# A change to a kernel

A Trainium2 kernel in Tile. Each change is traced through the code before it is run; then its result is given, and at the end why.

## The inputs

From the reference program:

~~~python
D_MODEL = 1024
BATCH = 1
SEQ = 512
DEPTH = 2
DEC_BATCH = 8
DEC_SEQ = 1
PAST_LEN = 2048
PAGE_SIZE = 128
N_META = 16
N_A_LAYERS = DEPTH // 2
N_B_LAYERS = DEPTH - N_A_LAYERS
SSM_EXPAND = 2
D_INNER = SSM_EXPAND * D_MODEL
SSM_HEAD_DIM = 64
SSM_HEADS = D_INNER // SSM_HEAD_DIM
SSM_GROUPS = 4
SSM_HEADS_PER_GROUP = SSM_HEADS // SSM_GROUPS
SSM_STATE = 128
D_CONV = 4
CONV_DIM = D_INNER + 2 * SSM_GROUPS * SSM_STATE
IN_PROJ_DIM = 2 * D_INNER + 2 * SSM_GROUPS * SSM_STATE + SSM_HEADS
SSD_CHUNK = 128
DIFF_HEADS = 8
DIFF_QK_DIM = 64
DIFF_V_DIM = 2 * DIFF_QK_DIM
ROT_DIM = DIFF_QK_DIM // 4
ROPE_THETA = 500000.0
Q_BLOCK = 128
D_FF = ((8 * D_MODEL + 3 * 256 - 1) // (3 * 256)) * 256
DEEPNORM_ALPHA = (2 * DEPTH) ** 0.25
DEEPNORM_BETA = (8 * DEPTH) ** -0.25
NORM_EPS = 1e-5
kernel_name = "yoco_mamba2_diffattn_decoder_step"
~~~

The reference program's inputs, by name, type and shape:

~~~text
x_prompt: float32 [1, 512, 1024]
x_sample: float32 [8, 1, 1024]
cache_k: float32 [160, 128, 8, 2, 64]
cache_v: float32 [160, 128, 8, 128]
state_ssm: float32 [1, 8, 32, 64, 128]
state_conv: float32 [1, 8, 3, 3072]
page_table: int32 [8, 16]
meta_tokens: float32 [16, 1024]
a_w_in: float32 [1, 1024, 5152]
a_conv_w: float32 [1, 4, 3072]
a_conv_b: float32 [1, 3072]
a_dt_bias: float32 [1, 32]
a_A_log: float32 [1, 32]
a_D: float32 [1, 32]
a_norm_w: float32 [1, 2048]
a_w_out: float32 [1, 2048, 1024]
kv_w_k: float32 [1024, 1024]
kv_w_v: float32 [1024, 1024]
b_w_q: float32 [1, 1024, 1024]
b_lambda: float32 [1, 4, 64]
b_subln_w: float32 [1, 128]
b_w_o: float32 [1, 1024, 1024]
ffn_w_gate: float32 [2, 1024, 2816]
ffn_w_up: float32 [2, 1024, 2816]
ffn_w_down: float32 [2, 2816, 1024]
ln_mix_w: float32 [2, 1024]
ln_mix_b: float32 [2, 1024]
ln_ffn_w: float32 [2, 1024]
ln_ffn_b: float32 [2, 1024]
~~~

## The kernel

This version passes the check below. Parts that the changes do not touch are left out, as marked.

~~~python
import heapq
import math
from contextlib import ExitStack
import numpy as np
import concourse.bass as bass
import concourse.tile as tile
from concourse import mybir
F32 = mybir.dt.float32
F32R = mybir.dt.float32r
BF16 = mybir.dt.bfloat16
I32 = mybir.dt.int32
AF = mybir.ActivationFunctionType
ALU = mybir.AluOpType
AX = mybir.AxisListType.X
PSUM = bass.MemoryType.PSUM
DRAM = bass.MemoryType.DRAM
P = 128
T = 536
NPR = 528
NB = 8
HM = ((0, 268), (268, 268))
FW, FH = ((16, 512),), ((16, 256), (272, 256))
HL = ((16, 260), (276, 260))
HK = ((0, 272), (272, 264))
HQ = ((16, 256), (272, 264))
ALPHA = 4.0 ** 0.25
EPS = 1e-5
LNW = 268
NE = 24
MSP = 15
ES0 = 24
KACT = (6, 7)
AHEAD = {'ln': 200, 'head': 0, 'ssd_group': 300, 'dec_softmax': 0, 'decode': 300, 'conv': 0, 'dec_ssm': -100}
QP, QL = 1.5, 1.0
SWAP = list(range(8, 16)) + list(range(8)) + list(range(16, 32))
Y = (3.0, 4.5, 1.5, 0.2, 2.0)
XBC = [m for g in range(4) for m in (32 + g, 36 + g, *range(16 + 4 * g, 20 + 4 * g))]
LAM0 = 0.8 - 0.6 * math.exp(-0.3)
CH = ((0, 16), (16, 128), (144, 128), (272, 128), (400, 128))
def bc(ap, axis, n):
    a = [list(x) for x in ap.ap]
    a.insert(axis, [0, n])
    return bass.AP(tensor=ap.tensor, offset=ap.offset, ap=a)
class Sched:
    def __init__(self):
        self.t = 0.0
        self.heap = []
        self.n = 0
        self.done = set()
        self.busy = False
    def spawn(self, gen, delay=0.0):
        self.n += 1
        heapq.heappush(self.heap, (self.t + delay, self.n, gen))
        return gen
# ... lines 55 to 70 left out
    def pump(self):
        if self.busy:
            return
        self.busy = True
        while self.heap and self.heap[0][0] <= self.t:
            self._step()
        self.busy = False
    def finish(self, gen):
        assert not self.busy
        self.busy = True
        while id(gen) not in self.done:
            self.t = max(self.t, self.heap[0][0])
            self._step()
        self.busy = False
class Kernel:
    def __init__(self, tc, ins, outs):
        self.tc, self.nc = tc, tc.nc
        self.i, self.o = ins, outs
        self.S = Sched()
        self.S.tc = tc
    def mmr(self, out, l, r, start, stop):
        self.S.t += max(r.free_size(), 256) / 2400.0
        return self.nc.tensor.matmul(out, lhsT=l, rhs=r, start=start, stop=stop)
    def mmf(self, out, l, r, start=True, stop=True, share=1):
        self.S.t += max(4 * r.free_size() / 2400.0, 0.21) / share
        return self.nc.tensor.matmul(out, lhsT=l, rhs=r, start=start, stop=stop)
    def tr(self, out, in_, n):
        self.S.t += 0.11
        return self.nc.tensor.transpose(out, in_, self.ident[:n, :n])
    def ps(self, tag):
        return self.pp.tile([P, 512], F32, tag=tag, name="ps_" + tag)
    def gps(self):
        t = self.ps("g%d" % (self.gi % self.gn))
        self.gi += 1
        return t
    def wplan(self):
        i = self.i
        q = []
        def add(name, m, k0, k1):
            q.append((name, m, k0, k1))
        add("w_dt", 0, 0, 8)
        for m in XBC + list(range(16)):
            add("w_in", m, 0, 8)
        def groups(*gs):
            for g in gs:
                for name, m, parts in g:
                    for k0, k1 in parts:
                        add(name, m, k0, k1)
# ... lines 119 to 140 left out
    def wensure(self, load, split):
        nc = self.nc
        while self.wload < min(load, len(self.wq)):
# ... lines 144 to 146 left out
            raw = self.wpool.tile([P, 8, P], F32, tag="raw", name="raw", bufs=3)
# ... lines 148 to 155 left out
        while self.wsplit < min(split, len(self.wq)):
            raw, n, mw = self.wt[self.wsplit]
            hi = self.wpool.tile([P, 8, P], F32R, tag="whi", name="whi", bufs=4)
            lo = self.wpool.tile([P, 8, P], F32R, tag="wlo", name="wlo", bufs=4)
# ... lines 160 to 165 left out
    def lo_engine(self):
        if self.phase == "attn":
            return self.nc.gpsimd
        return self.nc.vector
    def wget(self, n):
        i = self.wnext
        self.wnext += n
        self.wensure(i + n, i + n)
        out = [self.wt.pop(i + j) for j in range(n)]
        return out
    def wahead(self, n):
        self.wensure(self.wnext + max(n, 3), self.wnext + n)
    def unit(self, ps, chunks, xk, cols, m=P):
        c0, n = cols
        k = 0
        tot = sum(c[2] for c in chunks)
        for hi, lo, kc, mw in chunks:
            for j in range(kc):
# ... lines 184 to 186 left out
                self.mmr(ps[:m, :n], hi[:, j, :mw], xl, False, False)
                self.mmr(ps[:m, :n], lo[:, j, :mw], xh, False, k == tot - 1)
                k += 1
                if j % 2 == 1:
                    self.S.pump()
        self.S.pump()
    def split(self, hi, lo, x):
        self.nc.scalar.copy(hi, x)
        self.nc.vector.tensor_tensor(out=lo, in0=x, in1=hi.bitcast(F32), op=ALU.subtract)
    def ln_shift(self, m, tv, c0, n):
        V, A = self.nc.vector, self.nc.scalar
        kv = self.stat[0][:, c0:c0 + n]
        if m == 0:
            pk = self.ps(self.lnps[0])
            self.mmf(pk[:, :n], self.ones, tv)
            A.activation(kv, pk[:, :n], AF.Copy, scale=1.0 / P)
        V.tensor_tensor(out=tv, in0=tv, in1=kv, op=ALU.subtract)
    def ln_sum(self, m, tv, c0, n, fast, sq=None):
        V, A, G = self.nc.vector, self.nc.scalar, self.nc.gpsimd
        sv, qv = (x[:, c0:c0 + n] for x in self.stat[1:])
        E = V if fast else G
# ... lines 208 to 210 left out
        else:
            own = sq is not None
            sq = sq if own else self.scr(n)
            A.activation(sq, tv, AF.Square)
            (V if fast == 2 else G).tensor_tensor(out=sv, in0=sv, in1=tv, op=ALU.add)
            (V if own else E).tensor_tensor(out=qv, in0=qv, in1=sq, op=ALU.add)
    def ln(self, t3, s2, q2, li, n, hilo=None, xf_out=None, after=None):
        nc = self.nc
        V, A, G = nc.vector, nc.scalar, nc.gpsimd
# ... lines 220 to 223 left out
        md = self.sp.tile([P, 260], F32, tag="ln_md", name="ln_md")[:, :n]
        rs = self.sp.tile([P, 260], F32, tag="ln_rs", name="ln_rs")[:, :n]
        mdi = A.activation(md, pm[:, :n], AF.Copy, scale=1.0 / 1024)
        A.activation(rs, pm[:, :n], AF.Square, scale=1.0 / 1024)
        V.scalar_tensor_tensor(out=rs, in0=pv[:, :n], scalar=1.0 / 1024, in1=rs, op0=ALU.mult, op1=ALU.subtract)
        V.tensor_scalar(out=rs, in0=rs, scalar1=0.0, scalar2=None, op0=ALU.max)
        self.rsqrt(rs, rs, 1.0, mdi)
        for k in range(8):
            if k % 2 == 0:
                t2 = t3[:, k:k + 2, :]
                (G if k >= 4 and n > NE and not self.tight(li) else V).tensor_tensor(
                    out=t2, in0=t2, in1=bc(md, 1, 2), op=ALU.subtract)
                V.tensor_tensor(out=t2, in0=t2, in1=bc(rs, 1, 2), op=ALU.mult)
            w, b = self.lnw[:, li, k:k + 1], self.lnb[:, li, k:k + 1]
            if hilo is not None:
                hi, lo = hilo(k)
                A.activation(hi, t3[:, k, :], AF.Identity, bias=b, scale=w)
            if xf_out is not None:
                xf = xf_out(k)
            else:
                xf = self.sp.tile([P, LNW], F32, tag="lx", name="ln_xf", bufs=2)[:, :n]
            if (hilo is None and k % 2 == 0) or (self.tight(li) and k in KACT):
                A.activation(xf, t3[:, k, :], AF.Identity, bias=b, scale=w)
            else:
                E1 = V if self.tight(li) else G
                E1.tensor_scalar(out=xf, in0=t3[:, k, :], scalar1=w, scalar2=b, op0=ALU.mult, op1=ALU.add)
            if hilo is not None:
                (V if k % 2 == 0 or self.tight(li) else G).tensor_tensor(out=lo, in0=xf, in1=hi.bitcast(F32), op=ALU.subtract)
            if after is not None:
                after(k, xf)
    def lnp(self, t, li, c0, n, **kw):
        return self.ln(t[:, :, c0:c0 + n], self.stat[1][:, c0:c0 + n], self.stat[2][:, c0:c0 + n], li, n, **kw)
    def tight(self, li):
        return li in (1,)
    def rsqrt(self, out, in_, scale, after=None):
        A = self.nc.scalar
        p = out.partition_size()
        l = A.activation(out, in_, AF.Ln, bias=self.eps[:p, :], scale=scale)
        e = A.activation(out, out, AF.Exp, scale=-0.5)
        if after is not None:
            self.lastexp = e
            t = A.preload_act_table_set("natural_log_exp_and_others")
            self.order(after, t)
            self.order(t, l)
    def order(self, first, then):
        self.tc.add_manual_dep(then.ins, first.ins.name,
                               mybir.DependencyInfo(mybir.DependencyClass.NoSync, mybir.DependencyReason.DATA),
                               reason="order")
    def build(self):
        nc, tc = self.nc, self.tc
        with ExitStack() as ctx:
            self.cp = ctx.enter_context(tc.tile_pool(name="const", bufs=1))
            self.wpool = ctx.enter_context(tc.tile_pool(name="wts", bufs=1))
            self.rp = ctx.enter_context(tc.tile_pool(name="regions", bufs=1))
            self.dp = ctx.enter_context(tc.tile_pool(name="scratch", bufs=1, space=DRAM))
            self.pp = ctx.enter_context(tc.tile_pool(name="psum", bufs=1, space=PSUM))
# ... lines 280 to 286 left out
            with tc.tile_pool(name="mixer", bufs=1, side="right") as mp:
                self.mp = mp
                self.mixer()
            with tc.tile_pool(name="rest", bufs=1, side="right") as sp:
                self.sp = sp
                self.rest()
    def region(self, tag, shape, dt, name):
        if tag == "dA":
            return self.sp.tile(shape, dt, tag=tag, name=name)
        return self.rp.tile(shape, dt, tag=tag, name=name)
    def four(self, tag, dt, name):
        a = self.region(tag, [P, 3, T], dt, name)
        return [a[:, j, :] for j in range(3)] + [self.region(tag + "x", [P, T], dt, name + "x")]
    def scr(self, n):
        self.wi += 1
        return self.region(("R4ax", "R4bx")[self.wi % 2], [P, T], F32, "sgw")[:, :n]
    def consts(self):
        nc, i = self.nc, self.i
        cp = self.cp
        def load(name, shape, dt=F32):
            t = cp.tile(shape, dt, name="c_" + name, tag="c_" + name)
            self.later.append((t, i[name]))
            return t
        self.later = []
        self.ident = load("ident", [P, P])
        self.ones = cp.tile([P, P], F32, name="ones", tag="ones")
        nc.gpsimd.memset(self.ones, 1.0)
        self.eps = cp.tile([P, 1], F32, name="eps", tag="eps")
# ... lines 315 to 317 left out
    def mixer(self):
        nc, S, i, mp = self.nc, self.S, self.i, self.mp
        V, A, G = nc.vector, nc.scalar, nc.gpsimd
# ... lines 321 to 331 left out
        def load(name, shape, tag=None):
            t = mp.tile(shape, F32, name="m_" + name, tag=tag or "m_" + name)
            nc.sync.dma_start(out=t, in_=i[name])
            return t
# ... lines 336 to 338 left out
        cst = mp.tile([P, 24, 3, 8], F32, name="cst", tag="raw", bufs=2)
# ... lines 340 to 345 left out
        self.cpre = mp.tile([P, 24, 8], F32, name="cpre", tag="cpre")
        tmp = mp.tile([P, 24, 8], F32, name="ctmp", tag="dt_r")
# ... lines 348 to 351 left out
        self.cv = mp.tile([P, 24, 11], F32, name="cv", tag="cv")
        xk = lambda k: (self.xhi[:, k, :], self.xlo[:, k, :])
        ch = self.wget(1)
        self.dtT = mp.tile([32, T], F32, name="dtT", tag="t1", bufs=1)
        self.wahead(2)
        for c0, n in HM:
            ps = self.gps()
            self.unit(ps, ch, xk, (c0, n), m=32)
            A.copy(self.dtT[:, c0:c0 + n], ps[:32, :n])
        self.Bx = self.four("R4a", F32, "Bx")
        self.Cx = self.four("R4b", F32, "Cx")
        self.xs = [self.region("R2", [P, 8, T], F32, "xs0"), self.region("R3", [P, 8, T], F32, "xs1")]
        self.szE = self.region("R6", [P, 8, T], F32, "szE")
        self.sq = self.cp.tile([P, T], F32, name="sumsq", tag="sumsq")
        self.szs = mp.tile([P, 16, 8], F32, name="szs", tag="szs")
        dtg = S.spawn(self.dt_stage(dtb, alb), 1.5)
        ssd, dec = [], []
        for m in XBC:
            ch = self.wget(1)
            self.wahead(2)
            ci = m - 16
            raw = mp.tile([P, T + 3], F32, tag="raw", name="raw", bufs=2)
            G.memset(raw[:, 0:3], 0.0)
            dst = (self.Bx if ci < 20 else self.Cx)[ci % 4] if ci >= 16 else self.xs[ci // 8][:, ci % 8, :]
            for c0, n in HM:
                ps = self.gps()
                self.unit(ps, ch, xk, (c0, n))
                A.copy(raw[:, 3 + c0:3 + c0 + n], ps[:, :n])
                A.activation(dst[:, c0:c0 + n], ps[:, :n], AF.Identity, bias=self.cb[:, ci:ci + 1],
                             scale=self.cw[:, ci, 3:4])
            A.copy(self.cv[:, ci, :], ps[:, 257:268])
            S.spawn(self.conv(ci, raw, dst), 0.3)
            if ci < 16 and ci % 4 == 3:
                S.finish(dtg)
                prev = ssd[-1] if ssd else None
                ssd.append(self.ssd_group(ci // 4, prev))
                S.spawn(ssd[-1], 5.0)
                dec.append(self.dec_ssm(ci // 4, dec[-1] if dec else None))
                S.spawn(dec[-1], 7.0)
        yhi, ylo = {}, {}
        def part(k):
            return yhi[k // 4][k % 4] if k >= 8 else yhi[0][:, k, :], ylo[k // 8][:, k % 8, :]
        def split_y(k):
            y = self.xs[k // 8][:, k % 8, :]
            hi, lo = part(k)
            w = self.nw[:, k:k + 1]
            y, hi, lo = (x[:, 16:NPR] for x in (y, hi, lo))
            A.activation(hi, y, AF.Copy, scale=w)
            V.scalar_tensor_tensor(out=lo, in0=y, scalar=w, in1=hi.bitcast(F32), op0=ALU.mult, op1=ALU.subtract)
        for m in range(16):
# ... lines 402 to 417 left out
            for c0, n in HM:
                ps = self.gps()
                self.unit(ps, ch, xk, (c0, n))
                A.activation(self.szE[:, m % 4, c0:c0 + n], ps[:, :n], AF.Silu)
            if m < 12:
                G.tensor_scalar(out=self.szs[:, m, :], in0=self.szE[:, m % 4, NPR:], scalar1=1.0, scalar2=0.0,
# ... lines 424 to 427 left out
        st = mp.tile([P, 16, 8], F32, name="ssq", tag="dt_r")
# ... lines 429 to 438 left out
        self.y24 = self.cp.tile([P, 16, 32], F32, name="y24", tag="y24")
        G.memset(self.y24, 0.0)
        for r in range(2):
            b8 = slice(8 * r, 8 * r + 8)
            for d, c0, n in ((0, NPR, 8), (8, 0, 16)):
                V.tensor_tensor(out=self.y24[:, b8, d:d + n], in0=self.xs[r][:, :, c0:c0 + n],
# ... lines 445 to 450 left out
        for c0, n in HM:
            ps = self.ps("a")
            self.mmf(ps[:, :n], self.ones, self.sq[:, c0:c0 + n])
            self.rsqrt(self.rrms[:, c0:c0 + n], ps[:, :n], 1.0 / 2048)
    def conv(self, ci, raw, dst):
        V, A, G = self.nc.vector, self.nc.scalar, self.nc.gpsimd
        w = self.cw
        for k in (2, 1, 0):
            V.scalar_tensor_tensor(out=dst[:, :NPR], in0=raw[:, k:k + NPR], scalar=w[:, ci, k:k + 1],
                                   in1=dst[:, :NPR], op0=ALU.mult, op1=ALU.add)
        V.tensor_tensor(out=dst[:, NPR:], in0=dst[:, NPR:], in1=self.cpre[:, ci, :], op=ALU.add)
        yield 4.0
        A.activation(dst, dst, AF.Silu)
    def gate(self, k, n=NPR):
        V, A, G = self.nc.vector, self.nc.scalar, self.nc.gpsimd
        y = self.xs[k // 8][:, k % 8, :n]
        V.tensor_tensor(out=y, in0=y, in1=self.szE[:, k % 4, :n], op=ALU.mult)
        y = y[:, :NPR]
        if k == 0:
            A.activation(self.sq[:, :NPR], y, AF.Square)
        else:
            t = self.mp.tile([P, NPR], F32, tag="t1", name="gsq", bufs=1)
            A.activation(t, y, AF.Square)
            V.tensor_tensor(out=self.sq[:, :NPR], in0=self.sq[:, :NPR], in1=t, op=ALU.add)
    def dt_stage(self, dtb, alb):
        nc, mp = self.nc, self.mp
        V, A = nc.vector, nc.scalar
        pt = self.ps("a")
        self.tr(pt[:16, 0:32], self.dtT[:, 0:16], 32)
        for c in range(1, 5):
            self.tr(pt[:, 32 * c:32 * c + 32], self.dtT[:, CH[c][0]:CH[c][0] + P], 32)
        self.tr(pt[:8, 160:192], self.dtT[:, NPR:T], 32)
        small = lambda nm: mp.tile([P, 6, 32], F32, name=nm, tag="dt_" + nm)
# ... lines 484 to 487 left out
        V.tensor_tensor(out=x[:, 1:5, :], in0=pt[:, 32:160].rearrange("p (c h) -> p c h", h=32), in1=bc(dtb, 1, 4),
                        op=ALU.add)
        A.activation(alb, alb, AF.Exp)
        e, u, r = small("e"), small("u"), small("r")
        V.scalar_tensor_tensor(out=e, in0=x, scalar=-1.0, in1=x, op0=ALU.mult, op1=ALU.min)
        A.activation(e, e, AF.Exp)
        V.tensor_scalar(out=u, in0=e, scalar1=1.0, scalar2=None, op0=ALU.add)
        A.activation(dt, u, AF.Ln)
# ... lines 496 to 504 left out
        self.acs, self.dec = mp.tile([P, 5, 32], F32, name="acs", tag="dt_x"), mp.tile([P, 5, 32], F32, name="dec", tag="dt_e")
# ... lines 506 to 510 left out
        v3 = lambda ap: ap.rearrange("p (c h) -> p c h", h=32)
        A.copy(self.acs[:, 1:5, :], v3(pb[:, 32:160]))
        A.copy(self.acs[:16, 0, :], pb[:16, 0:32])
        A.activation(self.dec[:, 1:5, :], v3(pb[:, 288:416]), AF.Exp)
        A.activation(self.dec[:16, 0, :], pb[:16, 256:288], AF.Exp)
        V.tensor_tensor(out=self.dec[:, 1:5, :], in0=self.dec[:, 1:5, :], in1=self.dt[:, 1:5, :], op=ALU.mult)
        V.tensor_tensor(out=self.dec[:16, 0, :], in0=self.dec[:16, 0, :], in1=self.dt[:16, 0, :], op=ALU.mult)
        acsT = mp.tile([32, NPR], F32, name="acsT", tag="t1", bufs=1)
# ... lines 519 to 524 left out
        self.scr_acs = self.dp.tile([32, NPR], F32, name="scr_acs", tag="scr_acs")
        self.scr_chk = self.dp.tile([4, 8 * NPR], F32, name="scr_chk", tag="scr_chk")
        s = self.scr_chk
        for c0, n in CH:
            nc.sync.dma_start(out=bass.AP(tensor=s.tensor, offset=s.offset + 8 * c0,
                                          ap=[[8 * NPR, 4], [n, 8], [1, n]]), in_=acsT[:, c0:c0 + n])
        nc.sync.dma_start(out=self.scr_acs, in_=acsT)
        self.acsb = self.region("R5", [P, 8 * NPR], F32, "acsb")
        for c in range(5):
            self.load_acs(0, c)
# ... lines 535 to 537 left out
    def load_acs(self, g, c):
        c0, n = CH[c]
        s = self.scr_chk
        self.nc.sync.dma_start(out=self.acsb[:, 8 * c0:8 * c0 + 8 * n], in_=bass.AP(
            tensor=s.tensor, offset=s.offset + 8 * NPR * g + 8 * c0, ap=[[0, P], [1, 8 * n]]))
    def load_E(self, g):
        s = self.scr_acs
        for h2 in range(2):
            self.nc.sync.dma_start(out=self.Eg(g)[64 * h2:64 * h2 + 64], in_=bass.AP(
                tensor=s.tensor, offset=s.offset + (8 * g + h2) * NPR, ap=[[0, 64], [2 * NPR, 4], [1, NPR]]))
    def Eg(self, g):
        return self.szE[:, 0:4, :NPR] if g == 1 else self.szE[:, 4:8, :NPR]
    def ssd_group(self, g, prev):
        nc, mp = self.nc, self.mp
        V, A, G = nc.vector, nc.scalar, nc.gpsimd
        while prev is not None and id(prev) not in self.S.done:
            yield 1.0
        xs = lambda i: self.xs[g // 2][:, 4 * (g % 2) + i, :]
        B, C = self.Bx[g], self.Cx[g]
        if g in (1, 3):
            self.load_E(g + 1 if g == 1 else g)
        yield 3.0
        E = self.Eg(g)
        tot = mp.tile([P, 8, 5], F32, tag="tot", name="tot", bufs=2)
        Sp = None
        v8 = lambda ap: ap.rearrange("p (h d) -> p h d", d=64)
        for c, (c0, n) in enumerate(CH):
            hs = slice(8 * g, 8 * g + 8)
            pa, pb = self.ps("a"), self.ps("b")
            for i in range(4):
                self.tr(pa[:n, P * i:P * i + P], xs(i)[:, c0:c0 + n], P)
            self.tr(pb[:n, P:2 * P], B[:, c0:c0 + n], P)
            self.mmf(pb[:n, :n], B[:, c0:c0 + n], C[:, c0:c0 + n])
            Xdt = mp.tile([P, 512], F32, tag="Xdt", name="Xdt", bufs=1)
            Xde = mp.tile([P, 512], F32, tag="Xde", name="Xde", bufs=1)
            Bt = mp.tile([P, P], F32, tag="Bt", name="Bt", bufs=1)
            CBm = mp.tile([P, P], F32, tag="CBm", name="CBm", bufs=1)
            L = self.acsb[:, 8 * c0:8 * c0 + 8 * n].rearrange("p (h l) -> p h l", l=n)
            A.activation(tot[:, :, c], L[:, :, n - 1], AF.Exp)
            if c == 1:
                A.activation(E[:, :, 16:], E[:, :, 16:], AF.Exp)
            for h in range(8):
                A.activation(L[:n, h, :], L[:n, h, :], AF.Relu, scale=-1.0,
                             bias=self.acs[:n, c, 8 * g + h:8 * g + h + 1])
            A.activation(L[:n, :, :], L[:n, :, :], AF.Exp, scale=-1.0)
            A.copy(Bt[:n, :], pb[:n, P:2 * P])
            V.tensor_tensor(out=v8(Xdt[:n, :]), in0=v8(pa[:n, :]), in1=bc(self.dt[:n, c, hs], 2, 64), op=ALU.mult)
            V.tensor_tensor(out=CBm[:n, :n], in0=pb[:n, :n], in1=self.tri[:n, :n], op=ALU.mult)
            V.tensor_tensor(out=v8(Xde[:n, :]), in0=v8(pa[:n, :]), in1=bc(self.dec[:n, c, hs], 2, 64), op=ALU.mult)
            yield 2.0
            V.tensor_tensor(out=L[:n, :, :], in0=L[:n, :, :], in1=bc(CBm[:n, :n], 1, 8), op=ALU.mult)
            Sn = mp.tile([P, 512], F32, tag="S", name="S", bufs=2)
            if c > 0:
                V.tensor_tensor(out=v8(Sn), in0=v8(Sp), in1=bc(tot[:, :, c], 2, 64), op=ALU.mult)
            yield 2.0
            yd = self.ps("c").rearrange("p (i l) -> p i l", l=P)
# ... lines 594 to 612 left out
                self.load_acs(g + 1, c - 1)
            yield 1.0
        if g < 3:
            self.load_acs(g + 1, 4)
        for i in range(4):
            x = xs(i)[:, :NPR]
            V.scalar_tensor_tensor(out=x, in0=x, scalar=self.Dc[:, 4 * g + i:4 * g + i + 1], in1=E[:, i, :],
                                   op0=ALU.mult, op1=ALU.add)
        nc.sync.dma_start(out=self.o["ssm_p"][:, 512 * g:512 * g + 512], in_=Sp)
    def dec_ssm(self, g, prev):
        nc, mp, i = self.nc, self.mp, self.i
        V, A, G = nc.vector, nc.scalar, nc.gpsimd
        if g == 0:
            self.scr_rows = self.dp.tile([8, 2080], F32, name="scr_rows", tag="scr_rows")
            dAr = mp.tile([8, 32], F32, name="dAr", tag="dt_u")
            A.activation(dAr, self.a[:8, 5, :], AF.Exp)
            nc.gpsimd.dma_start(out=self.scr_rows[:, 2048:], in_=dAr)
        scr = self.scr_rows
        while prev is not None and id(prev) not in self.S.done:
            yield 1.0
        xs = self.xs[g // 2][:, 4 * (g % 2):4 * (g % 2) + 4, NPR:]
# ... lines 634 to 637 left out
        rows = mp.tile([8, 512], F32, name="rows", tag="dx", bufs=2)
        V.tensor_tensor(out=v8(rows), in0=v8(pa[:8, :]), in1=bc(self.dt[:8, 5, 8 * g:8 * g + 8], 2, 64), op=ALU.mult)
        nc.gpsimd.dma_start(out=scr[:, 512 * g:512 * g + 512], in_=rows)
        if g == 0:
            self.dA = mp.tile([P, 8, 32], F32, name="dA", tag="dA")
            nc.gpsimd.dma_start(out=self.dA, in_=bass.AP(tensor=scr.tensor, offset=scr.offset + 2048,
                                                         ap=[[0, P], [2080, 8], [1, 32]]))
        ysum = mp.tile([P, 512], F32, name="ysum", tag="ysum")
        yield 4.0
        for bq in range(2):
            sts = []
            for j in range(4):
                b = 4 * bq + j
                st = mp.tile([P, 512], F32, tag="st", name="st", bufs=5)
                dx = mp.tile([P, 512], F32, tag="dx", name="dx", bufs=2)
# ... lines 653 to 658 left out
                nc.gpsimd.dma_start(out=self.o["ssm_s"][b][:, 512 * g:512 * g + 512], in_=st)
                sts.append(st)
                yield 2.5
            pe = self.ps("e")
            last = None
            for j in (3, 0, 1, 2):
                mm = self.mmf(pe[32 * j:32 * j + 32, :], self.Cx[g][:, T - 32:T], sts[j], share=4)
                if last is not None:
                    self.order(last, mm)
                last = mm
            mk = self.rmask[:, bq:bq + 1]
            if bq == 0:
# ... lines 671 to 677 left out
        tmp = mp.tile([P, 4, 8], F32, name="ytmp", tag="ytmp")
# ... lines 679 to 683 left out
    def rest(self):
        nc, S, i, sp = self.nc, self.S, self.i, self.sp
        V, A, G = nc.vector, nc.scalar, nc.gpsimd
        self.stat = [sp.tile([P, T], F32, name="st" + x, tag="st" + x) for x in "ksq"]
        t = self.region("R6", [P, 8, T], F32, "t0")
        nc.sync.dma_start(out=t, in_=i["xT"])
        self.xs1 = sp.tile([P, 8, 32], F32, name="xs1", tag="xs1")
        G.memset(self.xs1, 0.0)
        def evac_out(m, ps, c0, n):
            tv = t[:, m, c0:c0 + n]
            p = ps[:, :n]
            V.tensor_tensor(out=p, in0=p, in1=self.rrms[:, c0:c0 + n], op=ALU.mult)
            V.scalar_tensor_tensor(out=tv, in0=tv, scalar=ALPHA, in1=p, op0=ALU.mult, op1=ALU.add)
            self.ln_shift(m, tv, c0, n)
            self.ln_sum(m, tv, c0, n, 2 * (m == 7), p)
        x1 = []
        def ln0(hf, c0, n):
            if hf == 0:
                x1.append(self.region("R2", [P, 8, T], F32R, "x1hi"))
                x1.append(self.region("R3", [P, 8, T], F32R, "x1lo"))
            return self.lnp(t, 0, c0, n, hilo=lambda k: tuple(x[:, k, c0:c0 + n] for x in x1))
        self.pt = sp.tile([1, P], I32, name="pt", tag="pt")
# ... lines 706 to 714 left out
        def lnps():
            self.lnps = "ab"
        def mk_x2():
            x2["h"] = self.region("R0", [P, 8, T], F32R, "x2hi")
            x2["l"] = self.region("R1", [P, 8, T], F32R, "x2lo")
        def lnf0(hf, c0, n):
            if hf == 0:
                mk_x2()
            return self.lnp(t2[0], 1, c0, n, hilo=lambda k: (x2["h"][:, k, c0:c0 + n], x2["l"][:, k, c0:c0 + n]))
        t2 = [None]
        def mk_t0():
            t2[0] = self.region("R6", [P, 8, T], F32, "t1")
            return t2[0]
# ... lines 728 to 734 left out
        def mk_t4():
            t4[0] = self.region("R0", [P, 8, T], F32, "t4")
            return t4[0]
        def lny(hf, c0, n):
            yf = self.region("R3" if hf == 0 else "R1", [P, 8, n], F32, "yf%d" % hf)
            def after(k, xf):
                if k % 2 == 1:
                    nc.sync.dma_start(out=self.o["y"][:, k - 1:k + 1, c0 - 16:c0 - 16 + n], in_=yf[:, k - 1:k + 1, :])
            return self.lnp(t4[0], 3, c0, n, xf_out=lambda k: yf[:, k, :], after=after)
# ... lines 744 to 746 left out
    def resid(self, tv, xh, xl, ps):
        V = self.nc.vector
        V.scalar_tensor_tensor(out=tv, in0=xh.bitcast(F32), scalar=ALPHA, in1=ps, op0=ALU.mult, op1=ALU.add)
        V.scalar_tensor_tensor(out=tv, in0=xl.bitcast(F32), scalar=ALPHA, in1=tv, op0=ALU.mult, op1=ALU.add)
    def proj(self, groups, xk, halves, evac, lnf, lasth=None):
        gens = []
        for gi, grp in enumerate(groups):
            last = gi == len(groups) - 1
            chs = [self.wget(nc_) for _, nc_ in grp]
            if not last:
                self.wahead(min(2, 4 - sum(n for _, n in grp)))
            for hf, (c0, n) in enumerate((lasth or halves) if last else halves):
                for (m, _), ch in zip(grp, chs):
                    ps = self.gps()
                    self.unit(ps, ch, xk, (c0, n))
                    evac(m, ps, c0, n)
                if last:
                    gens.append(self.S.spawn(lnf(hf, c0, n)) if lnf else None)
        self.wahead(2)
        return gens
    def ffn(self, xk, halves, mk_t, lnf, gens, after_first=None, lasth=None, regs=("R0", "R1")):
        nc, S, sp = self.nc, self.S, self.sp
        V, A = nc.vector, nc.scalar
        t = None
        for part in range(2):
# ... lines 772 to 777 left out
            while j < 11:
                first = part == 0 and j == 0 and gens is not None
                grp = [0, 1] if first else [j]
                chs = [self.wget(2) for _ in grp]
                if not first:
                    self.wahead(2)
                for hf, (c0, n) in enumerate((lasth or halves) if first else halves):
                    if first:
                        S.finish(gens[hf])
                        if hf == 1 and after_first is not None:
                            after_first()
                    for jj, (cg, cu) in zip(grp, chs):
                        pg, pu = self.gps(), None
                        self.unit(pg, [cg], xk, (c0, n))
                        sg = self.scr(n)
                        si = A.activation(sg, pg[:, :n], AF.Silu)
                        if self.lastexp is not None:
                            self.order(self.lastexp, si)
                            self.lastexp = None
                        pu = self.gps()
# ... lines 798 to 801 left out
                if first:
                    self.wahead(2)
                j += len(grp)
            if part == 0:
                t = mk_t()
            def evac(m, ps, c0, n):
                tv = t[:, m, c0:c0 + n]
                if part == 0:
                    xh, xl = xk(m)
                    self.resid(tv, xh[:, c0:c0 + n], xl[:, c0:c0 + n], ps[:, :n])
                    self.ln_shift(m, tv, c0, n)
                else:
                    V.tensor_tensor(out=tv, in0=tv, in1=ps[:, :n], op=ALU.add)
                    self.ln_sum(m, tv, c0, n, 2 * (m == 7))
# ... lines 816 to 820 left out
    def early_loads(self, t):
        nc, i, sp = self.nc, self.i, self.sp
        self.dd = sp.tile([P, 4, 1024], F32, name="dd", tag="dA")
# ... lines 824 to 827 left out
        for g in range(3):
            for w in ("w_gate0", "w_up0"):
                plan += [(w, 8 * g, min(8, 22 - 8 * g), k) for k in range(0, 8, 2)]
        plan += [("w_down0", 0, 8, k) for k in range(0, 22, 2)]
        plan += [("w_q", 0, 8, k) for k in range(0, 8, 2)]
        N = len(plan)
        self.eslots = [(r[0], d[0], r[1], d[1])[s % 4] if s < ES0 else d[s % 2] for s in range(N)]
        st = {"load": 0, "use": 0, "r5": False}
        def load(upto):
            while st["load"] < min(upto, N):
                s = st["load"]
                if s >= ES0 and not st["r5"] and s - st["use"] >= 2:
                    break
                w, m, nm, k = plan[s]
                nc.sync.dma_start(out=self.eslots[s][:, :nm, :],
                                  in_=i[w][m:m + nm][:, :, k:k + 2, :].rearrange("m p k c -> p m (k c)"))
                st["load"] += 1
        def get():
            load(st["use"] + (3 if st["use"] + 3 < ES0 or st["r5"] else 2))
            d = self.eslots[st["use"]]
            st["use"] += 1
            return d
        def r5():
            self.r5 = self.region("R5", [P, 4, 1024], F32, "r5")
            q = half(self.r5)
            st["r5"] = True
            s = st["load"]
            order = (q[0], d[0], d[1], q[1])
            for x in range(s, N):
                self.eslots[x] = order[(x - (N - 4)) % 4]
            self.kslot = [self.r5[:, 0, :], self.dd[:, 0, :], self.dd[:, 1, :]]
        self.early_r5 = r5
        load(4)
        return st, get
    def early(self, t):
        nc, S, i, sp = self.nc, self.S, self.i, self.sp
        V, A, G = nc.vector, nc.scalar, nc.gpsimd
        st, get = self.early_get
        def block8(nm, nk, xk, pace=3.2, after=None):
            ps = self.ps("a")
            for k0 in range(0, nk, 2):
                w = get()
                for k in range(2):
                    for j in range(nm // 2):
                        self.mmf(ps[32 * j:32 * j + 32, :256].rearrange("p (u c) -> p u c", c=P), xk(k0 + k),
                                 w[:, 2 * j:2 * j + 2, P * k:P * k + P], start=k0 + k == 0, stop=k0 + k == nk - 1,
                                 share=4)
                if after is not None:
                    after(k0)
                yield pace
            r = sp.tile([P, 256], F32, tag="d_ob", name="e_row", bufs=1)
            A.copy(r[:16 * nm, :], ps[:16 * nm, :256])
            st["row"] = r
        def tblock(nm):
            ps = self.ps("b")
            n = 16 * nm
            for u in range(2):
                self.tr(ps[:, P * u:P * u + n], st["row"][:n, P * u:P * u + P], n)
            return ps[:, :256].rearrange("p (u j b) -> p u j b", u=2, b=32)[:, :, :nm // 2, :]
        def norm(ts, li):
            ss = sp.tile([P, 2, NE], F32, name="ss", tag="idb")
            sq = sp.tile([P, 8, NE], F32, name="esq", tag="d_ob", bufs=1)
            pk = self.ps("c")
            self.mmf(pk[:, :NE], self.ones, ts[:, 0, :])
            A.activation(ss[:, 0, :], pk[:, :NE], AF.Copy, scale=1.0 / P)
            V.tensor_tensor(out=ts, in0=ts, in1=bc(ss[:, 0, :], 1, 8), op=ALU.subtract)
            A.activation(sq, ts, AF.Square)
            V.reduce_sum(ss[:, 0, :], ts.rearrange("p k b -> p b k"), axis=AX)
            V.reduce_sum(ss[:, 1, :], sq.rearrange("p k b -> p b k"), axis=AX)
            yield from self.ln(ts, ss[:, 0, :], ss[:, 1, :], li, NE, xf_out=lambda k: self.xs1[:, k, :NE])
        ts = sp.tile([P, 8, NE], F32, name="ts0", tag="hE")
# ... lines 899 to 901 left out
        for d, c0, n in ((0, NPR, 8), (8, 0, 16)):
# ... lines 903 to 909 left out
        hE = sp.tile([P, 22, 32], F32, name="hE", tag="hE")
        x1 = lambda k: self.xs1[:, k, :]
        for g in range(3):
            nm = min(8, 22 - 8 * g)
            yield from block8(nm, 8, x1)
            yield 0.8
            sg = sp.tile([P, 256], F32, tag="e_sg", name="e_sg")
# ... lines 917 to 923 left out
        ts = sp.tile([P, 8, NE], F32, name="ts", tag="hE")
# ... lines 925 to 933 left out
        qr = sp.tile([P, 256], F32, name="qr", tag="hE")
        rot = sp.tile([P, 2, 8], F32, name="rot", tag="e_rot")
        s = i["rot_s"]
        nc.gpsimd.dma_start(out=rot, in_=bass.AP(tensor=s.tensor, offset=s.offset, ap=[[0, P], [8, 2], [1, 8]]))
        def pages(k0):
            if k0 == 2:
                for n in range(2):
                    self.page("cache_k", n, self.kslot[n % 3])
# ... lines 942 to 945 left out
        tm = sp.tile([P, 4, 4, 8], F32, name="tm", tag="e_sg")
# ... lines 947 to 953 left out
        self.scr_q = self.dp.tile([8, 1024], F32, name="scr_q", tag="scr_q")
# ... lines 955 to 960 left out
    def page(self, cache, n, slot):
        nc = self.nc
        rv = nc.sync.value_load(self.pt[0:1, n:n + 1], min_val=0, max_val=159)
        nc.sync.dma_start(out=slot, in_=self.i[cache][bass.ds(rv, 1), :, :].rearrange("o p f -> (o p) f"))
    def decode(self):
        nc, S, i, sp = self.nc, self.S, self.i, self.sp
        V, A, G = nc.vector, nc.scalar, nc.gpsimd
# ... lines 968 to 970 left out
        self.Mb = sp.tile([P, 8, 16], F32, name="Mb", tag="Mb")
        self.Sb = sp.tile([P, 8, 16], F32, name="Sb", tag="Sb")
        self.oT = sp.tile([P, 8, 16], F32, name="oT", tag="oT")
        kq, vq = {}, {}
        N = 128
        def qload(b):
            q = self.scr_q
            nc.sync.dma_start(out=qslot[b % 2], in_=bass.AP(tensor=q.tensor, offset=q.offset + 1024 * b,
                                                            ap=[[0, P], [1, 1024]]))
        page = self.page
        VL = 24
# ... lines 982 to 984 left out
        for n in range(N + VL + 1):
            if n < N:
# ... lines 987 to 989 left out
                if p == 0:
                    sc = sp.tile([P, 288], F32, tag="sc", name="sc", bufs=3)
# ... lines 992 to 1015 left out
    def dec_softmax(self, b, sc):
        nc, sp = self.nc, self.sp
        V, A = nc.vector, nc.scalar
        s3 = sc[:, :256].rearrange("p (g c) -> p g c", c=16)
        mx = sp.tile([P, 16], F32, tag="d_mx", name="d_mx")
# ... lines 1021 to 1024 left out
        m1 = sp.tile([16, 1], F32, tag="d_m1", name="d_m1")
        dg = sp.tile([16, 16], F32, tag="d_dg", name="d_dg")
# ... lines 1027 to 1038 left out
    def dec_out(self, b, pe):
        sp = self.sp
        V, A = self.nc.vector, self.nc.scalar
        ob = sp.tile([P, 256], F32, tag="d_ob", name="d_ob", bufs=1)
        A.copy(ob, pe[:, :256])
        yield 1.0
        pc = self.ps("c")
        for r in range(2):
            self.tr(pc[:, P * r:P * r + P], ob[:, P * r:P * r + P], P)
        src = bass.AP(tensor=pc.tensor, offset=pc.offset, ap=[list(pc.ap[0]), [36, 4], [130, 2], [1, 2]])
        V.tensor_copy(self.oT[:, b, :].rearrange("p (j r c) -> p j r c", r=2, c=2), src)
    def attention(self, x2, gens):
        nc, S, i, sp = self.nc, self.S, self.i, self.sp
        V, A, G = nc.vector, nc.scalar, nc.gpsimd
# ... lines 1053 to 1067 left out
        self.vf = [self.cp.tile([P, T], F32, name="vf", tag="sumsq"), b4[2][:, :]]
# ... lines 1069 to 1073 left out
        self.qsm = sp.tile([P, 8, 8], F32, name="qsm", tag="qsm")
        self.ksm = sp.tile([P, 8, 8], F32, name="ksm", tag="ksm")
        self.vsm = sp.tile([P, 8, 8], F32, name="vsm", tag="vsm")
        self.oF = self.region("R3", [P, 8, T], F32, "oF")
        self.ohi = None
        lv = sp.tile([P, 4, 64], F32, name="lv", tag="d_ob", bufs=1)
        s = i["b_lambda"]
        nc.sync.dma_start(out=lv, in_=bass.AP(tensor=s.tensor, offset=s.offset, ap=[[0, P], [64, 4], [1, 64]]))
        l2 = sp.tile([P, 2], F32, name="l2", tag="l2")
# ... lines 1083 to 1085 left out
        self.nlam = sp.tile([P, 1], F32, name="nlam", tag="nlam")
        V.tensor_tensor(out=self.nlam, in0=l2[:, 1:2], in1=l2[:, 0:1], op=ALU.subtract)
        V.tensor_scalar(out=self.nlam, in0=self.nlam, scalar1=-LAM0, scalar2=None, op0=ALU.add)
        self.subw = sp.tile([P, 1], F32, name="subw", tag="subw")
        nc.sync.dma_start(out=self.subw, in_=i["subln_w"])
        V.tensor_scalar(out=self.subw, in0=self.subw, scalar1=1.0 - LAM0, scalar2=None, op0=ALU.mult)
        nz = sp.tile([P, P], F32, name="nz", tag="e_row", bufs=2)
        V.memset(nz, 0.0)
        kz = sp.tile([P, 2, 2, 2, 16], F32R, name="kz", tag="e_sg")
        A.copy(kz.rearrange("p s a b c -> p (s a b c)"), nz)
        self.kz = [kz[:, x] for x in range(2)]
        self.idb = sp.tile([P, P], BF16, name="idb", tag="idb")
        self.neg = sp.tile([P, P], BF16, name="neg", tag="neg")
        nt = sp.tile([P, P], F32, name="nt", tag="e_row", bufs=2)
# ... lines 1100 to 1105 left out
        def kvq(h, wi, ch, hf):
            c0, n = (HK if wi < 2 else HQ)[hf]
            ps = self.gps()
            self.unit(ps, ch, x2k, (c0, n))
            A.copy((self.kf, self.vf, self.qf)[wi][h % 2][:, c0:c0 + n], ps[:, :n])
# ... lines 1111 to 1131 left out
    def out_norm(self, x2, x3):
        nc, S = self.nc, self.S
        V, A = nc.vector, nc.scalar
# ... lines 1135 to 1162 left out
        for hf, (c0, n) in enumerate(HL):
# ... lines 1164 to 1175 left out
    def rotate(self, x, halves):
        V = self.nc.vector
        for c0, n in halves:
            x_ = x[:, c0:c0 + n]
            tm = self.sp.tile([P, LNW], F32, tag="lx", name="rot", bufs=2)[:, :n]
            V.stream_shuffle(tm, x_, SWAP)
            V.tensor_tensor(out=x_, in0=x_, in1=self.cos[:, c0:c0 + n], op=ALU.mult)
            V.tensor_tensor(out=tm, in0=tm, in1=self.sin[:, c0:c0 + n], op=ALU.mult)
            V.tensor_tensor(out=x_, in0=x_, in1=tm, op=ALU.add)
    def xps(self):
        t = self.ps(("c", "d", "g2")[self.xi % 3])
        self.xi += 1
        return t
    def head(self, h):
        nc, S, i, sp = self.nc, self.S, self.i, self.sp
        V, A, G = nc.vector, nc.scalar, nc.gpsimd
# ... lines 1192 to 1218 left out
        ss = sp.tile([P, 4], F32, tag="a_ss", name="a_ss", bufs=2)
        s0 = sp.tile([P, 4], F32, tag="a_s0", name="a_s0", bufs=2)
        ob = self.stat[1 + s2]
        def maps(b):
# ... lines 1223 to 1239 left out
            m = sp.tile([P, 4], F32, tag="a_m", name="a_m", bufs=2)
            sm = sp.tile([P, 5], F32, tag="a_s", name="a_s", bufs=2)
# ... lines 1242 to 1271 left out
        def values(b):
# ... lines 1273 to 1288 left out
            jk = sp.tile([P, P], F32, tag="e_row", name="jk", bufs=2)
# ... lines 1290 to 1303 left out
        rs = sp.tile([P, 4], F32, tag="a_rs", name="a_rs", bufs=2)
        V.tensor_tensor(out=ss, in0=ss, in1=s0, op=ALU.add)
        A.activation(rs, ss, AF.Ln, scale=1.0 / 128)
        A.activation(rs, rs, AF.Exp, scale=-0.5)
# ... lines 1308 to 1320 left out
    def split_w(self, hi, lo, x):
        self.nc.scalar.activation(hi, x, AF.Copy, scale=self.subw)
        self.nc.vector.scalar_tensor_tensor(out=lo, in0=x, scalar=self.subw, in1=hi.bitcast(F32), op0=ALU.mult,
                                            op1=ALU.subtract)
    def dec_final(self):
        nc, sp = self.nc, self.sp
        V, A = nc.vector, nc.scalar
        while self.nheads < 8:
            yield 0.5
        fin = sp.tile([P, 5, 8, 16], F32, name="fin", tag="hE")
# ... lines 1331 to 1335 left out
        blk = sp.tile([P, 256], F32, name="blk", tag="d_ob", bufs=1)
# ... lines 1337 to 1344 left out
        A.activation(eM, eM, AF.Exp, scale=0.125)
        A.activation(eN, eN, AF.Exp, scale=0.125)
# ... lines 1347 to 1368 left out
def pack(w):
    k, m = w.shape
    return np.ascontiguousarray(w.reshape(k // P, P, m // P, P).transpose(2, 1, 0, 3))
def cols(v):
    return np.ascontiguousarray(v.reshape(-1, P).T)
# ... lines 1374 to 1417 left out
    co, si = np.cos(ang).astype(f), np.sin(ang).astype(f)
# ... lines 1419 to 1430 left out
OUTS = {"y": (P, 8, 520), "k": (8, P, T), "v": (8, P, T), "ssm_p": (P, 2048), "conv_p": (P, 24, 3),
        "ssm_s": (8, P, 2048), "conv_s": (P, 24, 3, 8)}
def trace(nc, arrays):
    ins = {k: nc.dram_tensor("in_" + k, v.shape, mybir.dt.from_np(v.dtype), kind="ExternalInput").ap()
           for k, v in arrays.items()}
    outs = {k: nc.dram_tensor("out_" + k, s, F32, kind="ExternalOutput").ap() for k, s in OUTS.items()}
    with tile.TileContext(nc, schedule_with_timeline_sim=True) as tc:
        with tc.manual_schedule(engines={mybir.EngineType.SP}):
            Kernel(tc, ins, outs).build()
    return {"in_" + k: v for k, v in arrays.items()}
def unpack(r):
    g = {k: np.asarray(r["out_" + k]) for k in OUTS}
    y = g["y"].transpose(2, 1, 0).reshape(520, 1024)
    kT = g["k"].transpose(2, 0, 1).reshape(T, 8, 2, 64)
    vT = g["v"].transpose(2, 0, 1).reshape(T, 8, P)
    cs = g["conv_s"].transpose(3, 2, 1, 0).reshape(8, 3, 3072)
    cp = g["conv_p"].transpose(2, 1, 0).reshape(3, 3072)
    c = np.ascontiguousarray
    return (c(y[:512][None]), c(y[512:][:, None]), c(kT[:NPR][None]), c(vT[:NPR][None]),
            c(g["ssm_p"].T.reshape(1, 1, 32, 64, P)), c(cp[None, None]),
            c(kT[NPR:][:, None]), c(vT[NPR:][:, None]),
            c(g["ssm_s"].transpose(0, 2, 1).reshape(1, 8, 32, 64, P)), c(cs[None]))
def kernel(**inputs):
    import concourse.bacc as bacc
    from concourse.bass_utils import run_bass_kernel_spmd as run
    arrays = layout(inputs)
    nc = bacc.Bacc("TRN2", target_bir_lowering=False, num_devices=1)
    named = trace(nc, arrays)
    r = run(nc, [named], core_ids=[0])
    return unpack(r.results[0])
~~~

## The check

Each version is built for the chip and then run in the instruction-level simulator with its race detector on. The run must end, and the outputs must be finite and agree with the reference within bounds. A version can fail by a data race, a semaphore race, a deadlock, NaN or inf, wrong values, a read of memory that it has not written, or a refusal by the build. The simulator fills memory that was never written with NaN and refuses most reads of bytes that still belong to an earlier tile. Tile gives a tile its slot at its first write; tiles of one tag take their slots in the order in which the code first writes them, while other ready work may be reordered; a deadlock over slots is found when the kernel is built.

## Change 1, to the kernel above

~~~diff
--- before.py
+++ after.py
@@ -366,6 +366,7 @@
         self.szs = mp.tile([P, 16, 8], F32, name="szs", tag="szs")
         dtg = S.spawn(self.dt_stage(dtb, alb), 1.5)
         ssd, dec = [], []
+        self.pair = []
         for m in XBC:
             ch = self.wget(1)
             self.wahead(2)
@@ -459,8 +460,17 @@
             V.scalar_tensor_tensor(out=dst[:, :NPR], in0=raw[:, k:k + NPR], scalar=w[:, ci, k:k + 1],
                                    in1=dst[:, :NPR], op0=ALU.mult, op1=ALU.add)
         V.tensor_tensor(out=dst[:, NPR:], in0=dst[:, NPR:], in1=self.cpre[:, ci, :], op=ALU.add)
-        yield 4.0
-        A.activation(dst, dst, AF.Silu)
+        self.pair.append(dst)
+        if len(self.pair) < 2:
+            return
+        two, self.pair = self.pair, []
+        yield 3.0
+        last = None
+        for d in two:
+            si = A.activation(d, d, AF.Silu)
+            if last is not None:
+                self.order(last, si)
+            last = si
     def gate(self, k, n=NPR):
         V, A, G = self.nc.vector, self.nc.scalar, self.nc.gpsimd
         y = self.xs[k // 8][:, k % 8, :n]
@@ -561,8 +571,15 @@
         tot = mp.tile([P, 8, 5], F32, tag="tot", name="tot", bufs=2)
         Sp = None
         v8 = lambda ap: ap.rearrange("p (h d) -> p h d", d=64)
+        hs = slice(8 * g, 8 * g + 8)
+        def Lc(c):
+            c0, n = CH[c]
+            return self.acsb[:, 8 * c0:8 * c0 + 8 * n].rearrange("p (h l) -> p h l", l=n)
+        def relus(c):
+            L, n = Lc(c), CH[c][1]
+            sub = [(L[:n, h, :], self.acs[:n, c, 8 * g + h:8 * g + h + 1]) for h in range(8)]
+            return [(L[:n, :, :], L[:n, :, :], -1.0, sub)]
         for c, (c0, n) in enumerate(CH):
-            hs = slice(8 * g, 8 * g + 8)
             pa, pb = self.ps("a"), self.ps("b")
             for i in range(4):
                 self.tr(pa[:n, P * i:P * i + P], xs(i)[:, c0:c0 + n], P)
@@ -572,14 +589,12 @@
             Xde = mp.tile([P, 512], F32, tag="Xde", name="Xde", bufs=1)
             Bt = mp.tile([P, P], F32, tag="Bt", name="Bt", bufs=1)
             CBm = mp.tile([P, P], F32, tag="CBm", name="CBm", bufs=1)
-            L = self.acsb[:, 8 * c0:8 * c0 + 8 * n].rearrange("p (h l) -> p h l", l=n)
-            A.activation(tot[:, :, c], L[:, :, n - 1], AF.Exp)
-            if c == 1:
-                A.activation(E[:, :, 16:], E[:, :, 16:], AF.Exp)
-            for h in range(8):
-                A.activation(L[:n, h, :], L[:n, h, :], AF.Relu, scale=-1.0,
-                             bias=self.acs[:n, c, 8 * g + h:8 * g + h + 1])
-            A.activation(L[:n, :, :], L[:n, :, :], AF.Exp, scale=-1.0)
+            L = Lc(c)
+            if c == 0:
+                ex = [(tot[:, :, x], Lc(x)[:, :, CH[x][1] - 1], 1.0) for x in range(5)]
+                self.exps(ex + relus(0) + relus(1) + [(E[:, :, 16:], E[:, :, 16:], 1.0)])
+            elif c in (2, 4):
+                self.exps([e for x in range(c, min(c + 2, 5)) for e in relus(x)])
             A.copy(Bt[:n, :], pb[:n, P:2 * P])
             V.tensor_tensor(out=v8(Xdt[:n, :]), in0=v8(pa[:n, :]), in1=bc(self.dt[:n, c, hs], 2, 64), op=ALU.mult)
             V.tensor_tensor(out=CBm[:n, :n], in0=pb[:n, :n], in1=self.tri[:n, :n], op=ALU.mult)
@@ -619,6 +634,17 @@
             V.scalar_tensor_tensor(out=x, in0=x, scalar=self.Dc[:, 4 * g + i:4 * g + i + 1], in1=E[:, i, :],
                                    op0=ALU.mult, op1=ALU.add)
         nc.sync.dma_start(out=self.o["ssm_p"][:, 512 * g:512 * g + 512], in_=Sp)
+    def exps(self, todo):
+        A = self.nc.scalar
+        for e in todo:
+            for x, b in (e[3] if len(e) > 3 else ()):
+                A.activation(x, x, AF.Relu, scale=-1.0, bias=b)
+        last = None
+        for e in todo:
+            x = A.activation(e[0], e[1], AF.Exp, scale=e[2])
+            if last is not None:
+                self.order(last, x)
+            last = x
     def dec_ssm(self, g, prev):
         nc, mp, i = self.nc, self.mp, self.i
         V, A, G = nc.vector, nc.scalar, nc.gpsimd
~~~

### Trace

1. The hunks, in order.
 - `mixer`: `self.pair = []` is a new Python list, set before the `XBC` loop.
 - `conv`: the single Silu after `yield 4.0` becomes a Silu of two stored `dst` views after `yield 3.0`, with a NoSync edge between them. It touches `Bx`, `Cx` and `xs`.
 - `ssd_group` head: `hs` is hoisted, and `Lc(c)` and `relus(c)` are added. These are views of `acsb` (tag R5) and `acs`.
 - `ssd_group` loop: per-chunk `tot`, Relu, Exp and the E exp move into `self.exps(...)` calls at c = 0, 2 and 4.
 - `exps`: a new method that issues all Relus, then all Exps, with the Exps chained by `order`.

2. Do the pairs match up? `XBC` per g is `(32 + g, 36 + g, 16 + 4g .. 19 + 4g)`, and `ci = m - 16`, so group 0 gives ci 16, 20, 0, 1, 2, 3. That makes pairs (16,20), (0,1) and (2,3). Six per group over 4 groups is 24 convs in 12 pairs. The last group ends on ci 14, 15, so nothing is left unpaired. Each conv is spawned with delay 0.3 in order, and its first segment has no yield before the append, so the append order is the spawn order.

3. Does every Silu get traced before the SSD reads? The second conv of the last pair runs from t0 + 0.3 and yields 3.0, reaching about t0 + 3.3. `S.spawn(ssd[-1], 5.0)` starts the group at t0 + 5, and a further `yield 3.0` precedes the transposes, about t0 + 8. `dec_ssm` starts at t0 + 7. The body of `_step` is left out. In either reading of it (delay added to popped time or to `self.t`), the conv entry pops first, being earlier in the heap. For the first members of pairs, x0 waits only for x1, still ahead of ci 3's spawn plus 3.3. The order holds.

4. The generator form: `return` inside `conv` is legal, since a `yield` follows in the same function. `two, self.pair = self.pair, []` takes the list before another conv can append. `raw` is not read after the first segment, so its two slots are freed as before.

5. Can the NoSync edges close a cycle? `order(last, si)` makes the later-traced ACT instruction follow the earlier one. All edges, here and in `exps`, run forward in trace order, as data dependencies do. The Exp chain at c = 0 now waits on the loads of all five `acsb` chunks and of E. Those loads are traced earlier: in `dt_stage` for g = 0, and `load_acs(g + 1, c - 1)` and `load_acs(g + 1, 4)` by the end of the previous group, which `prev` makes the new group wait for. `load_E(3)` in group 3 is traced before its `yield 3.0`. No cycle appears.

6. Are chunks overwritten by the next group's load before use? At the end of chunk c the printed load overwrites chunk c − 1. The new schedule handles chunks 0 and 1 at c = 0, 2 and 3 at c = 2, 4 at c = 4. Chunk 3 is overwritten only at c = 4, after its multiply at c = 3. The `tot` columns are all taken at c = 0, while every chunk is still this group's. That timing is sound.

7. Shapes: `Lc(0)` is 8 heads of 16 columns and `Lc(x)` 8 of 128. `tot[:, :, x]` is [P,8], and so is `Lc(x)[:, :, n - 1]`. The Relu bias is `acs[:n, c, h]`, one value per partition, which the Trainium skill's ScalarE page allows as a pointer operand. `A.activation(e[0], e[1], AF.Exp, scale=e[2])` has scales 1.0 and −1.0. The closure variable `n` in `relus` and `Lc` is local to each. These are legal.

8. In what order does `exps` touch L? At c = 0 the list is `ex + relus(0) + relus(1) + [E]`: five `tot` reads first in the list. But the method runs two loops. The first loop visits every entry's `e[3]`: the `ex` entries have length 3 and give nothing, while the `relus` entries issue `A.activation(x, x, AF.Relu, scale=-1.0, bias=b)` in place on `L[:n, h, :]`, for chunk 0 (16 partitions) and chunk 1 (128 partitions). Only then does the second loop issue `tot[:, :, x] <- Exp(Lc(x)[:, :, n - 1])`.

9. Is the last column among the overwritten bytes? Relu covers `L[:n, h, :]`, columns 0 to n − 1, so yes. The removed code issued `A.activation(tot[:, :, c], L[:, :, n - 1], AF.Exp)` before the Relus. Now Tile records a read after write: Exp depends on the Relu, on every schedule. For x = 2, 3, 4 the Relus come at c = 2 and c = 4, so those `tot` columns are right. For x = 0, partitions 0..15 are wrong, but the printed use is `if c > 0`, so column 0 is not seen to matter. For x = 1 all 128 partitions are wrong.

10. What value results? The right `tot[:, :, 1]` is exp(acs_last), the decay over the chunk, at most 1 (acs accumulates dt times a negative rate, as the usual SSD form and the negated exponents indicate; the lines that form it are left out). The new value at partition p is exp(relu(acs_p − acs_last)). Since acs falls along the chunk, this is a growth factor of at least 1, largest at partition 0, where it is the inverse of nearly the whole chunk's decay.

11. Where does it go? At c = 1, `V.tensor_tensor(out=v8(Sn), in0=v8(Sp), in1=bc(tot[:, :, c], 2, 64), op=ALU.mult)` scales the meta-chunk state. `Sn` carries into later chunks' outputs and `ssm_p`.

12. Finite or not? fp32 exp overflows above about 88. The exponent is the sum of 127 steps of dt·|a|, so any head with an average above about 0.7 per step overflows. The draws of `A_log` and `dt_bias` are not printed. With rates of up to 16 and dt near 0.1, usual for this layer, the sum is near 200. The in-place Relu itself exists to keep a masked exponent of this same difference from growing, which hints that it gets large. Among 32 heads one overflow suffices. Then `tot` is inf, inf times the state is inf, and a later decay that underflows to 0 gives NaN. Without overflow the result would be finite and wrong.

13. Remaining place: the E exp moved from c = 1 to c = 0 touches columns 16 onward only, loaded before. Chunk 0's columns are untouched by it. The lines writing E per chunk are left out, but 16: at c = 0 precedes any of them.

14. Weighing: the pairing, edges and loads close. The Relu-before-`tot` order is certain on every schedule and corrupts chunk 1's carry in every group. The forecast is a numeric failure, with inf or NaN from the inverted decay the likelier form and finite wrong values second.

Verdict before the run: it produces NaN or inf (chance of passing: 3 in 100).

### Result

The version produced NaN or inf.

~~~text
NonfiniteError: dt.float32@acsb_392_set+255:[[4224, 128], [128, 8]]_acted has 52 nonfinite elements, 5.078125%
~~~

## Trying a fix

Step 9 found this fault. `acsb` offset 255 is 128 + 127, the last column of chunk 1; 52 nonfinite results are 5.078125% of 128 × 8. A repair can read every `tot` column before Relu overwrites it; issuing Relus per entry inside the chained loop does so.

~~~diff
--- before.py
+++ after.py
@@ -637,9 +637,8 @@
     def exps(self, todo):
         A = self.nc.scalar
+        last = None
         for e in todo:
             for x, b in (e[3] if len(e) > 3 else ()):
                 A.activation(x, x, AF.Relu, scale=-1.0, bias=b)
-        last = None
-        for e in todo:
             x = A.activation(e[0], e[1], AF.Exp, scale=e[2])
             if last is not None:
~~~

The five `ex` entries lead the list, so their Exps are now traced before any Relu on `acsb`, and the write-after-read dependency keeps that order. The calls at c = 2 and c = 4 hold only Relu entries on disjoint chunks. All edges still run forward and no tile is added. What remains is a fault in the Silu pairing or the early E exponential that the NaN hid; the printed lines show none, so passing is likely. Chance of passing: 90 in 100.

The patched version passed the check.

The run confirms that the printed check now passes with finite, agreeing outputs; the patched version was not run on a chip. The patch cures the fault: each `tot` column is read before the Relus rewrite it. The pairing, the early reads and the Exp chain stay. It gives up tracing all Relus of a call ahead of the chunks' own Exps, which a separate earlier pass for the `tot` entries would keep.

## Why change 1 failed

Tile takes a dependency from the order in which the code traces accesses to the same bytes, so an in-place write traced before a read is what that read sees, on every schedule. Before the change, each chunk's `tot` line stood ahead of its Relus and protected the column. A chip would be harmed too: by the Trainium skill's ScalarE page, ACTIVATE computes `func(scale * in + bias)` on whatever the operand then holds.

The trace in hindsight. The forecast was right. Steps 8 and 9 decided it, by following the two loops of `exps` and finding column n − 1 among the overwritten bytes; step 10 gave the inverted decay.

Step 12 chose overflow over finite wrong values by a guess at rates and dt that are not printed; the message settles it, and it supports step 10's assumed falling acs. Steps 3 and 13 rested on left-out lines (`_step`, the E writes), and step 6 on a load whose guard is left out; the patched version keeps those parts and passes. The later inf times 0 giving NaN was not seen, as the check stopped at the Exp.

To carry over. When separate per-item activations are batched into a helper that runs all in-place passes before all others, check whether any listed read that needs the old value takes it from bytes that an in-place pass in the same call overwrites first.
